# A change to a kernel

A Trainium2 kernel in raw Bass. Each change is traced through the code before it is run; then its result is given, and at the end why.

## The inputs

From the reference program:

~~~python
D_MODEL = 2048
BATCH = 1
SEQ = 256
DEPTH = 2
MIX_WIDTH = D_MODEL
HEAD_DIM = 128
ATTN_WIDTH = MIX_WIDTH // 2
N_HEADS = ATTN_WIDTH // HEAD_DIM
POOL_WIDTH = MIX_WIDTH - ATTN_WIDTH
POOL_WINDOWS = (2, 4, 8, 16)
N_POOL_GROUPS = len(POOL_WINDOWS)
POOL_GROUP = POOL_WIDTH // N_POOL_GROUPS
IN_WIDTH = 3 * ATTN_WIDTH + POOL_WIDTH
DILATED_CONFIGS = ((128, 1), (512, 4), (2048, 16))
Q_BLOCK = 64
ROPE_DIM = HEAD_DIM // 4
ROPE_THETA = 500000.0
D_FF = 4 * D_MODEL
EPS = 1e-6
NEG_BIG = -1e30
kernel_name = "hybrid_dilated_attn_multiscale_pool_encoder"
_drawn_inputs = setup_inputs
def setup_inputs(seed: int = 0) -> dict:
    key = jax.random.key(seed)
    ks = jax.random.split(key, 16)
    f32 = jnp.float32
    def gain(k, n):
        return 1.0 + 0.05 * jax.random.normal(k, (DEPTH, n), f32)
    x = jax.random.normal(ks[0], (BATCH, SEQ, D_MODEL), f32)
    positions = jnp.broadcast_to(jnp.arange(SEQ, dtype=jnp.int32), (BATCH, SEQ))
    return {
        "x": x,
        "positions": positions,
        "g_mix_pre": gain(ks[1], D_MODEL),
        "w_in": jax.random.normal(ks[2], (DEPTH, D_MODEL, IN_WIDTH), f32) * D_MODEL ** -0.5,
        "g_attn_out": gain(ks[3], ATTN_WIDTH),
        "w_pool": jax.random.normal(ks[4], (DEPTH, N_POOL_GROUPS, POOL_GROUP, POOL_GROUP), f32) * POOL_GROUP ** -0.5,
        "pool_scale": 1.0 + 0.1 * jax.random.normal(ks[5], (DEPTH, POOL_WIDTH), f32),
        "g_pool_out": gain(ks[6], POOL_WIDTH),
        "w_out": jax.random.normal(ks[7], (DEPTH, MIX_WIDTH, D_MODEL), f32) * MIX_WIDTH ** -0.5,
        "g_mix_post": gain(ks[8], D_MODEL),
        "g_ffn_pre": gain(ks[9], D_MODEL),
        "w_up": jax.random.normal(ks[10], (DEPTH, D_MODEL, D_FF), f32) * D_MODEL ** -0.5,
        "w_down": jax.random.normal(ks[11], (DEPTH, D_FF, D_MODEL), f32) * D_FF ** -0.5,
        "g_ffn_post": gain(ks[12], D_MODEL),
    }
def setup_inputs(seed=0):
    import zlib
    import numpy as np
    out = dict(_drawn_inputs(seed))
    spreads = {}
    factors = {}
    for name, (base, spread) in spreads.items():
        noise = np.random.default_rng([zlib.crc32(name.encode()), seed]).standard_normal(out[name].shape)
        drawn = base * np.exp(spread * noise) if base else spread * noise
        out[name] = __import__('jax').numpy.asarray(drawn.astype(out[name].dtype))
    for name, factor in factors.items():
        out[name] = (out[name] * factor).astype(out[name].dtype)
    return out
~~~

## The kernel

This version passes the check below. Parts that the changes do not touch are left out, as marked.

~~~python
import numpy as np
import concourse.bass as bass
from concourse import mybir
F32 = mybir.dt.float32
F32R = mybir.dt.float32r
I32 = mybir.dt.int32
ALU = mybir.AluOpType
ACT = mybir.ActivationFunctionType
AX = mybir.AxisListType
P = 128
D = 2048
SEQ = 256
DEPTH = 2
T = SEQ // P
HALF_W = D // 2
HEADS = HALF_W // 128
WINDOWS = (2, 4, 8, 16)
GROUP = HALF_W // len(WINDOWS)
D_FF = 4 * D
ROPE = 32
THETA = 500000.0
EPS = 1e-6
NEG_BIG = -1e30
CH = 512
KT = D // P
PAIRS = 4
FF_GROUPS = D_FF // D
UNITS_A = 8
CHUNKS = D // CH
# ... lines 30 to 33 left out
HU_LAYER = HU_F + FF_GROUPS * HU_GROUP
ACC_B1 = UNITS_A
# ... lines 36 to 65 stand in the diff
T_INIT = 2 * CHUNKS
def trunc_bits(v, bits):
    m, e = np.frexp(v)
    return float(np.ldexp(np.trunc(np.ldexp(m, bits)), int(e) - bits))
def build(nc, x_in, positions, g_mix_pre, w_in, g_attn_out, w_pool, pool_scale, g_pool_out,
# ... lines 71 to 73 left out
        at = top[0]
# ... lines 75 to 77 left out
    def at(name, shape, dtype, offset):
        return nc.alloc_sbuf_tensor_at(name, shape, dtype, offset=offset)
    def own(name, shape, dtype=F32):
        return at(name, shape, dtype, region(4 * int(np.prod(shape[1:]))))
# ... lines 82 to 92 left out
    o_sqsum = at("o_sqsum", [P, 2 * SEQ], F32, r_h + 14336)
    r_f = region(2 * 4 * KT * SEQ)
# ... lines 95 to 112 stand in the diff
    xg = at("xg", [P, XG_SLOTS, CH], F32, r_xg)
# ... lines 114 to 131 stand in the diff
    den = own("den", [P, HEADS, T])
    rden = own("rden", [P, HEADS, T])
    minus_half = own("minus_half", [P, 2])
    minus_one = own("minus_one", [P, 1])
    ones = own("ones", [P, 1])
# ... lines 137 to 141 left out
    acc_pair = [nc.alloc_psum_tensor(f"acc_pair{t}", [P, 2, CH], F32) for t in range(T)]
    acc_bank = [pair[:, 0, :] for pair in acc_pair]
    s_bank = [pair[:, 1, :] for pair in acc_pair]
    t_bank = [nc.alloc_psum_tensor(f"t_bank{n}", [P, CH], F32) for n in range(2)]
    o_bank = nc.alloc_psum_tensor("o_bank", [P, CH], F32)
    ssa_bank = nc.alloc_psum_tensor("ssa_bank", [P, CH], F32)
    sem = nc.alloc_semaphore
    gains_loaded, others_loaded, pos_loaded = (sem("gains_loaded"), sem("others_loaded"),
                                               sem("pos_loaded"))
# ... lines 151 to 157 stand in the diff
    acc_done = sem("acc_done")
    acc_free = [sem(f"acc_free{t}") for t in range(T)]
    tb_done = [sem(f"tb_done{n}") for n in range(2)]
    tb_free = [sem(f"tb_free{n}") for n in range(2)]
    x_ready, xg_ready = sem("x_ready"), sem("xg_ready")
# ... lines 163 to 177 stand in the diff
    o_done, o_squared, o_summed = sem("o_done"), sem("o_squared"), sem("o_summed")
    ssa_done = sem("ssa_done")
    def h_cols(t):
        return slice(t * P, (t + 1) * P)
    def c_cols(c):
        return slice(c * CH, (c + 1) * CH)
    ld = bass.ds
# ... lines 185 to 190 left out
    def result_stands(eng, t, result, hu):
        if t == 0:
            eng.wait_ge(acc_done, result + 1)
        else:
            eng.wait_ge(w_used, RING + PAIRS * hu + PAIRS)
    with nc.Block() as block:
        @block.sync
        def _(sp):
            x_rows = x_in[0].rearrange("(t p) d -> t p d", p=P)
            sp.dma_start(x[:, 0, 0:D // 2], x_rows[0][:, 0:D // 2]).then_inc(x_loaded[0], 16)
            def load_half(w, l, row, col, hu):
                for p in range(PAIRS):
                    sp.wait_ge(lo_made, hu * PAIRS + p + 1)
                    src = w[ld(l, 1), ld(row + p * 2 * P, 2 * P), ld(col, CH)]
                    sp.dma_start(raw[:, p, :].rearrange("p (k c) -> p k c", k=2),
                                 src.rearrange("a (k p) c -> p (a k) c", p=P)
                                 ).then_inc(raw_loaded[p], 16)
            def load_unit(w, l, row, col, hu):
                load_half(w, l, row, col, hu)
                load_half(w, l, row + HALF_W, col, hu + 1)
            def load_post_row(g, l):
                src = g[ld(l, 1), :].to_broadcast([P, D])
                sp.dma_start(post_row[:, :], src).then_inc(post_row_loaded, 16)
            def load_group(l, g):
                hu = l * HU_LAYER + HU_F + g * HU_GROUP
                with sp.Fori(0, CHUNKS) as u:
# ... lines 217 to 226 stand in the diff
                row += n
            sp.dma_start(pos_i[:, :], positions[0].rearrange("(t p) -> p t", p=P),
                         allow_slow_non_contiguous=True).then_inc(pos_loaded, 16)
# ... lines 230 to 245 stand in the diff
                with sp.Fori(0, CHUNKS) as c:
                    load_half(w_out, l, HALF_W, c * CH, hu + HU_B1 + c)
# ... lines 248 to 251 left out
                sp.wait_ge(post_ready, T_INIT + l * 4 * CHUNKS + 2 * CHUNKS)
# ... lines 253 to 255 left out
            for t in range(T):
                for c in range(CHUNKS):
                    sp.wait_ge(x_ready, 16 * DEPTH + t * CHUNKS + c + 1)
# ... lines 259 to 261 left out
        def _(pe):
# ... lines 263 to 337 left out
            pe.sem_inc(w_used, RING)
            for n in range(2):
                pe.sem_inc(acc_free[n], 1)
            pe.wait_ge(ident_made, 2)
            pe.wait_ge(gains_loaded, 16)
            pe.transpose(s_bank[0][:, 0:2 * KT], rows_mix[:, :], ident[0:2 * KT, 0:2 * KT]
# ... lines 344 to 351 stand in the diff
                a0 = l * ACC_LAYER
                xg0 = XG_SLOTS + l * XG_LAYER
                h_before = h_first_unit(l, 0)
                def first_before(n, p):
# ... lines 356 to 358 left out
                    if (n, p) == (1, 3):
                        if l < 1:
# ... lines 361 to 404 stand in the diff
                    for e in range(2):
# ... lines 406 to 413 stand in the diff
                                    t_bank[e][:, n * SEQ + t * P:n * SEQ + (t + 1) * P],
                                    proj[:, first_unit + h // 4, t, h_cols(h % 4)], ident[:, :])
                        tr.then_inc(tb_done[e], 1)
                def scores(c):
# ... lines 418 to 424 stand in the diff
                            mm = pe.matmul(s_bank[e][:, t * SEQ:(t + 1) * SEQ],
                                           qk_t[:, e, h_cols(t)], qk_t[:, e, SEQ:2 * SEQ],
                                           start=True, stop=True)
                        mm.then_inc(s_done, 1)
# ... lines 429 to 438 left out
                def mix_values(c):
                    if c == 0:
                        for t in range(T):
                            pe.wait_ge(acc_free[t], a0 + 8 + 1)
                    else:
                        pe.wait_ge(xg_ready, l * XG_LAYER + XG_O + c)
                        pe.wait_ge(o_squared, l * 4 + c)
                    for e in range(2):
                        h = 2 * c + e
                        pe.wait_ge(tb_free[e], l * 8 + 2 * c + 2)
                        for kt in range(T):
                            mm = pe.matmul(o_bank[:, e * SEQ:(e + 1) * SEQ],
                                           proj[:, 6 + h // 4, kt, h_cols(h % 4)],
                                           probs_t[:, e, kt, :], start=kt == 0, stop=kt == 1)
# ... lines 453 to 487 stand in the diff
                            pair(t, p, hu0 + HU_B1 + c, c % 2, f_hi, f_lo, 8, acc_bank[t],
                                 True, True, a0 + ACC_B1 + c)
# ... lines 490 to 561 left out
        def _(act):
            def split_hi(hu, half, which=range(PAIRS)):
                for p in which:
                    act.wait_ge(raw_loaded[p], hu * 16 + 16)
                    act.wait_ge(w_used, hu * PAIRS + p + 1)
                    act.copy(w_hi[:, half * PAIRS + p, :], raw[:, p, :]).then_inc(hi_made, 1)
# ... lines 568 to 573 left out
            def stationary_hi(i, dst, slot, k):
                act.wait_ge(xg_ready, i + 1)
                act.copy(dst, xg[:, slot, :].rearrange("p (k n) -> p k n", k=k)).then_inc(st_hi, 1)
# ... lines 577 to 582 left out
            def h_squares(l, h, t):
                for c in range(CHUNKS):
                    i = t * CHUNKS + c
                    act.wait_ge(x_ready, l * 16 + 8 * h + i + 1)
                    if h or i:
                        act.wait_ge(sq_done, l * SQ_LAYER + (0, SQ_H2)[h] + i)
                    act.activation(junk[:, :], x[:, t, c_cols(c)], ACT.Square,
                                   accum_out=ss_x[:, t, c:c + 1]).then_inc(sq_done, 1)
# ... lines 591 to 595 left out
            def take_proj(l, u, t):
                act.wait_ge(rstd_ready, T + l * RS_LAYER + RS_X1 + t + 1)
                result_stands(act, t, l * ACC_LAYER + u, l * HU_LAYER + u * 2 + 1)
                act.mul(proj_out(u, t), acc_bank[t][:, :], rstd[:, COL_X1 + t:COL_X1 + t + 1]
# ... lines 600 to 606 stand in the diff
                          ).then_inc(gains_loaded, 16)
            act.dma_start(x[:, 0, D // 2:], x_rows[0][:, D // 2:]).then_inc(x_loaded[1], 16)
            act.wait_ge(ones_made, 1)
            act.copy(warm[:, :], ones[:, :]).then_inc(warm_done, 1)
            act.wait_ge(gain_ready, 1)
# ... lines 612 to 618 left out
            for l in range(DEPTH):
                hu0 = l * HU_LAYER
                a0 = l * ACC_LAYER
                xg0 = l * XG_LAYER
                h_first_unit(l, 0, hu0)
                take_proj(l, 0, 0)
# ... lines 625 to 631 stand in the diff
                    take_proj(l, u, 1)
                if l < 1:
                    act.wait_ge(angle_ready, 1)
                    act.activation(sin_t[:, :, :], rt[0][:, :, :], ACT.Sin
# ... lines 636 to 661 stand in the diff
                        act.copy(qk_t[:, e, :], t_bank[e][:, :]).then_inc(tb_free[e], 1)
# ... lines 663 to 747 left out
                def turned_unit(g, u, hu):
                    turned_hi(g, u, 0)
                    split_hi(hu + 2, 0)
                    split_hi(hu + 3, 1)
                    turned_hi(g, u, 1)
# ... lines 753 to 794 left out
        def _(dve):
            def split_lo(hu, half, which=range(PAIRS)):
                for p in which:
                    dve.wait_ge(hi_made, hu * PAIRS + p + 1)
                    slot = half * PAIRS + p
                    dve.tensor_tensor(w_lo[:, slot, :], raw[:, p, :],
                                      w_hi[:, slot, :].bitcast(F32), ALU.subtract
                                      ).then_inc(lo_made, 1)
            def scaled(i, slot, bank, g, k):
                dve.wait_ge(st_lo, i + 1)
                dve.tensor_tensor(
                    xg[:, slot, :].rearrange("p (k n) -> p k n", k=k),
                    bank[:, :].rearrange("p (k n) -> p k n", k=k),
                    gain[:, g:g + k, None].to_broadcast([P, k, CH // k]), ALU.mult
                    ).then_inc(xg_ready, 1)
            def mean(col, src):
                dve.tensor_scalar(src, src, 1.0 / D, EPS, ALU.mult, ALU.add,
                                  accum_out=mean_sq[:, col:col + 1]).then_inc(mean_ready, 1)
            def add_posts(l, h, which):
                for i in which:
# ... lines 815 to 823 stand in the diff
                for i in which:
                    t, c = i // CHUNKS, i % CHUNKS
                    g = (G_MIX, G_FFN)[h] + 4 * c
                    for n in range(2):
                        dve.wait_ge(h_hi_made, h_pair(l, h, i) + 2)
                        for j in (2 * n, 2 * n + 1):
                            lo = dve.scalar_tensor_tensor(
# ... lines 831 to 834 left out
                        lo.then_inc(h_lo_made, 1)
# ... lines 836 to 859 left out
            dve.wait_ge(gain_ready, 1)
            dve.wait_ge(x_loaded[1], 16)
            dve.sem_inc(x_ready, 2)
# ... lines 863 to 871 left out
            dve.sem_inc(x_ready, 4)
# ... lines 873 to 890 stand in the diff
                a0 = l * ACC_LAYER
                xg0 = l * XG_LAYER
                if l > 0:
                    h_first_unit(l, 0, hu0)
# ... lines 895 to 905 stand in the diff
                    qk = proj[:, 2:6, t, :].rearrange("p u (h d) -> p u h d", d=P)
# ... lines 907 to 912 left out
                    for n, (a, b) in enumerate(((x1, cs), (x2, sn), (x2, cs), (x1, sn))):
                        dve.tensor_tensor(rope_tmp[:, n], a, b, ALU.mult).then_inc(rope_step, 1)
                    dve.wait_ge(rope_step, step + 4)
                    dve.tensor_tensor(x1, rope_tmp[:, 0], rope_tmp[:, 1], ALU.subtract
                                      ).then_inc(rope_step, 1)
# ... lines 918 to 947 stand in the diff
                        dve.wait_ge(s_done, l * HEADS + h + 1)
                        if c > 0:
                            dve.wait_ge(tb_done[e], l * TB_LAYER + TB_QK + 2 * c)
                        dve.scalar_tensor_tensor(
                            probs[:, e].rearrange("p t n -> p (t n)"), s_bank[e][:, :],
                            float(P) ** -0.5, bias[:, :, :].rearrange("p t n -> p (t n)"),
                            ALU.mult, ALU.add).then_inc(score_ready, 1)
# ... lines 955 to 1055 left out
                def group(g, first, last):
                    hu = hu0 + HU_F + g * HU_GROUP
                    def turned_unit(u):
                        turned_square(g, u, 0)
                        split_lo(hu + u * 2 + 2, 0, (0,))
                        turned_lo(g, u, 0)
                        split_lo(hu + u * 2 + 2, 0, (1, 2, 3))
                        split_lo(hu + u * 2 + 3, 1, (0, 1, 2))
                        turned_square(g, u, 1)
                        split_lo(hu + u * 2 + 3, 1, (3,))
                        turned_lo(g, u, 1)
# ... lines 1067 to 1075 left out
                    if first:
                        dve.wait_ge(rstd_ready, T + l * RS_LAYER + RS_X2 + T)
# ... lines 1078 to 1081 left out
                        down_sum(g, c, 1, first)
                    if not last:
# ... lines 1084 to 1090 stand in the diff
                    down_sum(g, c, 0, first)
                    mean_post(SQ_F, ff_order(0, c), COL_POST2, 0)
                    add_posts(l + 1, 0, range(4))
                    if l < DEPTH - 1:
                        dve.wait_ge(gain_ready, 4 + 2 * l + 2)
# ... lines 1096 to 1101 stand in the diff
                        split_lo(hu + HU_GROUP + 1, 1, (0,))
                    mean_post(SQ_F, ff_order(1, c), COL_POST2, 1)
# ... lines 1104 to 1113 left out
        def _(pool):
            def stationary_lo(i, hi, lo, slot, k):
                pool.wait_ge(st_hi, i + 1)
                pool.tensor_tensor(lo, xg[:, slot, :].rearrange("p (k n) -> p k n", k=k),
                                   hi.bitcast(F32), ALU.subtract).then_inc(st_lo, 1)
# ... lines 1119 to 1126 left out
            def post_gain(l, h, t, c):
                pool.wait_ge(sq_done, l * SQ_LAYER + (SQ_F, SQ_B2)[h]
                             + (ff_order, mix_order)[h](t, c) + 1)
                part = acc[:, t, c_cols(c)]
                pool.tensor_tensor(part, part, post_row[:, c_cols(c)], ALU.mult
                                   ).then_inc(post_ready, 1)
# ... lines 1133 to 1143 left out
            def step(ins):
                steps[0] += 1
                ins.then_inc(table_step, 1)
                pool.wait_ge(table_step, steps[0])
# ... lines 1148 to 1196 left out
            def bias_table():
# ... lines 1198 to 1214 left out
                for n in (2, 3):
                    step(pool.tensor_scalar(m, c, float(n), float(np.log(n)), ALU.is_equal,
# ... lines 1217 to 1256 stand in the diff
                                  f_lo[:, 2 * c:2 * c + 2, :], c % 2, 2)
                root(l, RS_A, COL_A, 2)
# ... lines 1259 to 1268 left out
                for c in range(CHUNKS - 1):
                    for t in range(T):
                        post_gain(l, 0, t, c)
# ... lines 1272 to 1278 stand in the diff
    import concourse.bacc as bacc
# ... lines 1280 to 1291 left out
~~~

## The check

Each version is built for the chip and then run in the instruction-level simulator with its race detector on. The run must end, and the outputs must be finite and agree with the reference within bounds. A version can fail by a data race, a semaphore race, a deadlock, NaN or inf, wrong values, a read of memory that it has not written, or a refusal by the build. The simulator fills memory that was never written with NaN and refuses most reads of bytes that still belong to an earlier tile.

## Change 1, to the kernel above

~~~diff
--- before.py
+++ after.py
@@ -36,30 +36,25 @@
 ACC_B2 = ACC_B1 + CHUNKS
 ACC_F = ACC_B2 + CHUNKS
 ACC_LAYER = ACC_F + FF_GROUPS * 2 * CHUNKS
-TB_Y = 4
-TB_QK = 6
-TB_H2 = 14
-TB_F = 18
+TB_QK = 4
+TB_H2 = 12
+TB_F = 16
 TB_LAYER = TB_F + 1
-XG_Y = 0
-XG_O = 4
-XG_LAYER = 8
-SQ_Y = 8
-SQ_B2 = 10
-SQ_H2 = 18
-SQ_F = 26
-SQ_LAYER = 34
+XG_O = 0
+XG_LAYER = 4
+SQ_B2 = 8
+SQ_H2 = 16
+SQ_F = 24
+SQ_LAYER = 32
 RS_X1, RS_P, RS_A, RS_POST1, RS_X2, RS_POST2 = 0, 2, 3, 4, 6, 8
 RS_LAYER = 10
 COL_X1, COL_P, COL_A, COL_POST1, COL_X2, COL_POST2 = 0, 2, 4, 6, 8, 10
-G_MIX, G_FFN, G_ATTN, G_POOL, G_LAYER = 0, 16, 32, 40, 48
-Y_ORDER = [(0, 0), (1, 0), (0, 1), (1, 1)]
+G_MIX, G_FFN, G_ATTN, G_POOL, G_SCALE, G_LAYER = 0, 16, 32, 40, 48, 56
 def mix_order(t, c):
     return 4 * (c // 2) + 2 * t + c % 2
 def ff_order(t, c):
     return 2 * c + t
-BAND = P + max(WINDOWS) // 2
-BAND_AT = SEQ - BAND
+EDGE = max(WINDOWS) // 2
 RING = 2 * PAIRS
 RAW = PAIRS
 XG_SLOTS = 2
@@ -95,18 +90,22 @@
     f_hi = at("f_hi", [P, KT, SEQ], F32R, r_f)
     f_lo = at("f_lo", [P, KT, SEQ], F32R, r_f + 4 * KT * SEQ)
     w_pool_s = at("w_pool_s", [P, len(WINDOWS) * 2, GROUP], F32, r_f)
-    scale_row = at("scale_row", [P, HALF_W], F32, r_f + 4 * KT * SEQ)
+    r_u = r_f + 4 * 8 * SEQ
+    wide_row = SEQ + 2 * EDGE
+    u_sum = [at(f"u_sum{n}", [P, 2, wide_row], F32, r_u + 8 * wide_row * n) for n in range(2)]
+    rstd_row = at("rstd_row", [P, SEQ], F32, r_u + 16 * wide_row)
+    u_t = at("u_t", [P, 8, wide_row], F32, r_u + 16 * wide_row + 4 * SEQ)
+    y_sq = at("y_sq", [P, 2, 2 * SEQ], F32, r_f + 4 * KT * SEQ)
+    y_sum = at("y_sum", [P, 2 * SEQ], F32, r_f + 4 * KT * SEQ + 16 * SEQ)
     r_acc = region(4 * T * D)
     acc = at("acc", [P, T, D], F32, r_acc)
     pooled_t = at("pooled_t", [P, 2 * len(WINDOWS), SEQ], F32, r_acc)
-    tmp_i = at("tmp_i", [P, T, SEQ], I32, r_acc)
-    tmp = [at(f"tmp{n}", [P, T, SEQ], F32, r_acc + 2048 * (n + 1)) for n in range(3)]
+    tmp_i = at("tmp_i", [P, T, SEQ], I32, r_acc + 4 * D)
+    tmp = [at(f"tmp{n}", [P, T, SEQ], F32, r_acc + 4 * D + 2048 * (n + 1)) for n in range(3)]
     r_qkv = region(4 * 6 * T * CH)
     assert r_qkv == r_acc + 4 * T * D
     proj = at("proj", [P, UNITS_A, T, CH], F32, r_acc + 4 * D)
-    y = at("y", [P, 2, T, CH], F32, r_acc + 4 * D)
     junk = at("junk", [P, CH], F32, r_qkv + 4 * T * CH)
-    junk_y = at("junk_y", [P, 2, CH], F32, r_acc)
     act_f = at("act_f", [P, T, CH], F32, r_qkv)
     post_row = own("post_row", [P, D])
     r_xg = region(4 * XG_SLOTS * CH)
@@ -114,18 +113,17 @@
     rope_tmp = at("rope_tmp", [P, 4, 4, 4, ROPE // 2], F32, r_xg)
     ident = own("ident", [P, P])
     bias = own("bias", [P, T, SEQ])
-    band = own("band", [P, len(WINDOWS), T, BAND])
+    over_count = own("over_count", [P, len(WINDOWS), SEQ])
     rows_mix = at("rows_mix", [2 * KT, P], F32, r_f)
-    rows_others = at("rows_others", [4 * KT, P], F32, r_f + 4 * P)
+    rows_others = at("rows_others", [5 * KT, P], F32, r_f + 4 * P)
     gains_d = own("gains_d", [P, 2, DEPTH + 1, KT])
-    gains_half = own("gains_half", [P, 2, DEPTH + 1, KT // 2])
+    gains_half = own("gains_half", [P, 3, DEPTH + 1, KT // 2])
     gain = own("gain", [P, G_LAYER])
     cos_t = own("cos_t", [P, T, ROPE // 2])
     sin_t = own("sin_t", [P, T, ROPE // 2])
     pos_i = own("pos_i", [P, T], I32)
     ss_x = own("ss_x", [P, T, CHUNKS])
     ss_post = own("ss_post", [P, T, CHUNKS])
-    ss_p = own("ss_p", [P, T])
     mean_sq = own("mean_sq", [P, 12])
     rstd = own("rstd", [P, 12])
     neg_max = own("neg_max", [P, HEADS, T])
@@ -151,7 +149,7 @@
     ones_made, warm_done = sem("ones_made"), sem("warm_done")
     x_loaded = [sem(f"x_loaded{n}") for n in range(3)]
     raw_loaded = [sem(f"raw_loaded{p}") for p in range(RAW)]
-    pool_w_loaded, scale_loaded = sem("pool_w_loaded"), sem("scale_loaded")
+    pool_w_loaded = sem("pool_w_loaded")
     post_row_loaded = sem("post_row_loaded")
     stored = sem("stored")
     hi_made, lo_made, w_used = sem("hi_made"), sem("lo_made"), sem("w_used")
@@ -163,15 +161,17 @@
     st_hi, st_lo = sem("st_hi"), sem("st_lo")
     h_hi_made, h_lo_made = sem("h_hi_made"), sem("h_lo_made")
     sq_done, mean_ready, rstd_ready = sem("sq_done"), sem("mean_ready"), sem("rstd_ready")
-    post_ready = sem("post_ready")
+    post_ready, last_ready = sem("post_ready"), sem("last_ready")
     f_ready, fhi_made, flo_made = sem("f_ready"), sem("fhi_made"), sem("flo_made")
     setup_done, gains_turned, gains_ready, gain_ready = (sem("setup_done"), sem("gains_turned"),
                                                          sem("gains_ready"), sem("gain_ready"))
-    ident_made, table_step, band_ready, bias_ready = (sem("ident_made"), sem("table_step"),
-                                                      sem("band_ready"), sem("bias_ready"))
+    ident_made, table_step, count_ready, bias_ready = (sem("ident_made"), sem("table_step"),
+                                                      sem("count_ready"), sem("bias_ready"))
     angle_ready, rope_table_ready = sem("angle_ready"), sem("rope_table_ready")
-    pooled_done, pooled_ready, y_done, y_ready = (sem("pooled_done"), sem("pooled_ready"),
-                                                  sem("y_done"), sem("y_ready"))
+    row_done, row_ready = sem("row_done"), sem("row_ready")
+    u_step, pooled_ready, y_done = sem("u_step"), sem("pooled_ready"), sem("y_done")
+    y_squared, y_hi_made, y_lo_made = sem("y_squared"), sem("y_hi_made"), sem("y_lo_made")
+    y_summed, ssy_done = sem("y_summed"), sem("ssy_done")
     rope_step = sem("rope_step")
     s_done, score_ready, max_ready = sem("s_done"), sem("score_ready"), sem("max_ready")
     exp_done, rden_ready, prob_ready = sem("exp_done"), sem("rden_ready"), sem("prob_ready")
@@ -217,10 +217,10 @@
                     load_unit(w_up, l, 0, g * D + u * CH, hu + u * 2)
                 with sp.Fori(0, CHUNKS) as c:
                     load_unit(w_down, l, g * D, c * CH, hu + 2 * CHUNKS + c * 2)
-            load_half(w_in, 0, 0, 3 * HALF_W, 0)
+            load_half(w_in, 0, 0, 0, 0)
             sp.dma_start(x[:, 1, :], x_rows[1]).then_inc(x_loaded[2], 16)
             row = 0
-            for g in (g_ffn_pre, g_attn_out, g_pool_out):
+            for g in (g_ffn_pre, g_attn_out, g_pool_out, pool_scale):
                 n = DEPTH * g.shape[1] // P
                 sp.dma_start(rows_others[row:row + n, :], g.rearrange("l (k p) -> (l k) p", p=P)
                              ).then_inc(others_loaded, 16)
@@ -230,16 +230,15 @@
             for l in range(DEPTH):
                 hu = l * HU_LAYER
                 if l > 0:
-                    load_half(w_in, l, 0, 3 * HALF_W, hu)
-                load_half(w_in, l, HALF_W, 3 * HALF_W, hu + 1)
-                load_unit(w_in, l, 0, 3 * HALF_W + CH, hu + 2)
+                    load_half(w_in, l, 0, 0, hu)
+                load_half(w_in, l, HALF_W, 0, hu + 1)
+                load_unit(w_in, l, 0, 3 * HALF_W, hu + 2)
                 sp.wait_ge(acc_done, l * ACC_LAYER + 1)
                 sp.dma_start(w_pool_s[:, :, :],
                              w_pool[ld(l, 1)].rearrange("a g (c p) d -> p (a g c) d", p=P)
                              ).then_inc(pool_w_loaded, 16)
-                sp.dma_start(scale_row[:, :], pool_scale[ld(l, 1), :].to_broadcast([P, HALF_W])
-                             ).then_inc(scale_loaded, 16)
-                with sp.Fori(0, 6) as u:
+                load_unit(w_in, l, 0, 3 * HALF_W + CH, hu + 4)
+                with sp.Fori(1, 6) as u:
                     load_unit(w_in, l, 0, u * CH, hu + 4 + u * 2)
                 sp.wait_ge(post_ready, T_INIT + l * 4 * CHUNKS)
                 load_post_row(g_mix_post, l)
@@ -344,8 +343,8 @@
                          ).then_inc(gains_turned, 1)
             h_turns(0, 0, (0, 1))
             def others_turn():
-                pe.wait_ge(others_loaded, 16 * 3)
-                pe.transpose(s_bank[1][:, 0:4 * KT], rows_others[:, :], ident[0:4 * KT, 0:4 * KT]
+                pe.wait_ge(others_loaded, 16 * 4)
+                pe.transpose(s_bank[1][:, 0:5 * KT], rows_others[:, :], ident[0:5 * KT, 0:5 * KT]
                              ).then_inc(gains_turned, 1)
             for l in range(DEPTH):
                 hu0 = l * HU_LAYER
@@ -361,44 +360,36 @@
                             others_turn()
                     h_before(n, p)
                 unit(hu0, a0, h_hi, h_lo, first_before)
-                with pe.Fori(1, 6) as u:
+                def spread_rstd(n, p):
+                    if (n, p) == (0, 2):
+                        pe.wait_ge(rstd_ready, T + l * RS_LAYER + RS_X1 + T)
+                        for t in range(T):
+                            mm = pe.matmul(o_bank[:, h_cols(t)],
+                                           rstd[:, COL_X1 + t:COL_X1 + t + 1].to_broadcast([P, P]),
+                                           ident[:, :], start=True, stop=True)
+                        mm.then_inc(row_done, 1)
+                turned_unit(hu0 + 2, a0 + 1)
+                turned_unit(hu0 + 4, a0 + 2, spread_rstd)
+                with pe.Fori(3, 6) as u:
                     unit(hu0 + u * 2, a0 + u, h_hi, h_lo)
-                def pooled(g):
+                def pool_out(g):
+                    pe.wait_ge(pooled_ready, l * 4 + 4)
                     if g >= 2:
-                        pe.wait_ge(pooled_ready, l * 4 + g - 1)
-                    for ct in range(2):
-                        ch = g * GROUP + ct * P
-                        src = [proj[:, ch // CH, t, ch % CH:ch % CH + P] for t in range(T)]
-                        dst = s_bank[g % 2]
-                        o = ct * SEQ
-                        pe.matmul(dst[:, o:o + BAND], src[0], band[:, g, 0, :],
-                                  start=True, stop=False)
-                        pe.matmul(dst[:, o + BAND_AT:o + BAND], src[1],
-                                  band[:, g, 1, 0:BAND - BAND_AT], start=False, stop=True)
-                        mm = pe.matmul(dst[:, o + BAND:o + SEQ], src[1],
-                                       band[:, g, 1, BAND - BAND_AT:BAND], start=True, stop=True)
-                    mm.then_inc(pooled_done, 1)
-                def pool_out(g):
-                    pe.wait_ge(pooled_ready, l * 4 + g + 1)
-                    if g < 2:
-                        pe.wait_ge(pooled_ready, l * 4 + g + 3)
-                    else:
-                        pe.wait_ge(y_ready, l * 4 + g - 1)
+                        pe.wait_ge(y_lo_made, l * 4 + g - 1)
+                    for m in range(2):
+                        for ct in range(2):
+                            mm = pe.matmul(s_bank[g % 2][:, m * SEQ:(m + 1) * SEQ],
+                                           w_pool_s[:, 2 * g + ct, m * P:(m + 1) * P],
+                                           pooled_t[:, 2 * g + ct, :], start=ct == 0, stop=ct == 1)
+                    mm.then_inc(y_done, 1)
+                def sum_y():
+                    pe.wait_ge(y_summed, l * 4 + 4)
                     for t in range(T):
-                        for ct in range(2):
-                            mm = pe.matmul(s_bank[g % 2][:, t * GROUP:(t + 1) * GROUP],
-                                           pooled_t[:, 2 * g + ct, h_cols(t)],
-                                           w_pool_s[:, 2 * g + ct, :], start=ct == 0, stop=ct == 1)
-                    mm.then_inc(y_done, 1)
-                def y_turn(i):
-                    t, c = Y_ORDER[i]
-                    pe.wait_ge(y_ready, l * 4 + 2 * c + 2)
-                    if i >= 2:
-                        pe.wait_ge(xg_ready, l * XG_LAYER + XG_Y + i - 1)
-                    for j in range(4):
-                        tr = pe.transpose(t_bank[i % 2][:, h_cols(j)],
-                                          y[:, c, t, h_cols(j)], ident[:, :])
-                    tr.then_inc(tb_done[i % 2], 1)
+                        for m in range(2):
+                            mm = pe.matmul(ssa_bank[:, T + t:T + t + 1],
+                                           y_sum[:, m * SEQ + t * P:m * SEQ + (t + 1) * P],
+                                           ones[:, :], start=m == 0, stop=m == 1)
+                    mm.then_inc(ssy_done, 1)
                 def turn_qk(c):
                     if c == 0:
                         pe.wait_ge(rope_step, l * 12 + 12)
@@ -406,8 +397,6 @@
                         h = 2 * c + e
                         if c > 0:
                             pe.wait_ge(tb_free[e], l * 8 + 2 * c)
-                        else:
-                            pe.wait_ge(xg_ready, l * XG_LAYER + XG_Y + 3 + e)
                         for n, first_unit in enumerate((2, 4)):
                             for t in range(T):
                                 tr = pe.transpose(
@@ -418,7 +407,7 @@
                     for e in range(2):
                         pe.wait_ge(tb_free[e], l * 8 + 2 * c + 1)
                         if c == 0:
-                            pe.wait_ge(y_ready, l * 4 + 3 + e)
+                            pe.wait_ge(y_lo_made, l * 4 + 3 + e)
                         else:
                             pe.wait_ge(score_ready, l * HEADS + 2 * c + e - 1)
                         for t in range(T):
@@ -453,35 +442,22 @@
                     mm.then_inc(o_done, 1)
                 def with_v0(n, p):
                     if (n, p) == (0, 2):
-                        for t in range(T):
-                            pe.wait_ge(acc_free[t], a0 + 2 + 1)
-                        pe.wait_ge(band_ready, 1)
-                        pooled(0)
-                        pooled(1)
-                    if (n, p) == (1, 2):
-                        pooled(2)
-                        pooled(3)
-                    if (n, p) == (2, 2):
                         pe.wait_ge(pool_w_loaded, l * 16 + 16)
                         pool_out(0)
                         pool_out(1)
-                    if (n, p) == (3, 2):
+                    if (n, p) == (2, 2):
                         pool_out(2)
                         pool_out(3)
                 def with_v1(n, p):
-                    if (n, p) == (0, 2):
-                        y_turn(0)
-                        y_turn(1)
                     if (n, p) == (1, 2):
-                        y_turn(2)
-                        y_turn(3)
+                        sum_y()
                     if (n, p) == (2, 2):
                         turn_qk(0)
                     if (n, p) == (3, 0):
                         scores(0)
                 unit(hu0 + 12, a0 + 6, h_hi, h_lo, with_v0)
                 unit(hu0 + 14, a0 + 7, h_hi, h_lo, with_v1)
-                pe.wait_ge(st_lo, xg0 + XG_O)
+                pe.wait_ge(y_lo_made, l * 4 + 4)
                 for c in range(CHUNKS):
                     for t in range(T):
                         for p in range(PAIRS):
@@ -600,7 +576,7 @@
                         ).then_inc(acc_free[t], 1)
             def proj_out(u, t):
                 if isinstance(u, int):
-                    return proj[:, u, t, :]
+                    return proj[:, max(u, 2), t, :]
                 return proj[:, ld(u, 1), t, :].rearrange("p a c -> p (a c)")
             x_rows = x_in[0].rearrange("(t p) d -> t p d", p=P)
             act.dma_start(rows_mix[:, :], g_mix_pre.rearrange("l (k p) -> (l k) p", p=P)
@@ -625,7 +601,13 @@
                 split_hi(hu0 + 2, 0)
                 split_hi(hu0 + 3, 1)
                 take_proj(l, 0, 1)
-                with act.Fori(1, 6) as u:
+                split_hi(hu0 + 4, 0)
+                split_hi(hu0 + 5, 1)
+                act.wait_ge(row_done, l + 1)
+                act.copy(rstd_row[:, :], o_bank[:, 0:SEQ]).then_inc(row_ready, 1)
+                split_hi(hu0 + 6, 0)
+                split_hi(hu0 + 7, 1)
+                with act.Fori(3, 6) as u:
                     take_proj(l, u, 0)
                     split_hi(hu0 + u * 2 + 2, 0)
                     split_hi(hu0 + u * 2 + 3, 1)
@@ -636,26 +618,29 @@
                                    ).then_inc(rope_table_ready, 1)
                     act.activation(cos_t[:, :, :], rt[1][:, :, :], ACT.Sin
                                    ).then_inc(rope_table_ready, 1)
-                def take_pooled(g):
-                    act.wait_ge(pooled_done, l * 4 + g + 1)
-                    act.copy(pooled_t[:, 2 * g:2 * g + 2, :],
-                             s_bank[g % 2][:, :].rearrange("p (c n) -> p c n", c=2)
-                             ).then_inc(pooled_ready, 1)
-                for g in range(4):
-                    take_pooled(g)
+                def y_parts(g):
+                    act.wait_ge(y_done, l * 4 + g + 1)
+                    if g >= 2:
+                        act.wait_ge(y_summed, l * 4 + g - 1)
+                    for m in range(2):
+                        col = G_SCALE + 2 * g + m
+                        sq = act.activation(y_sq[:, g % 2, m * SEQ:(m + 1) * SEQ],
+                                            s_bank[g % 2][:, m * SEQ:(m + 1) * SEQ], ACT.Square,
+                                            scale=gain[:, col:col + 1])
+                    sq.then_inc(y_squared, 1)
+                    for m in range(2):
+                        col = G_POOL + 2 * g + m
+                        hi = act.mul(f_hi[:, 8 + 2 * g + m, :],
+                                     s_bank[g % 2][:, m * SEQ:(m + 1) * SEQ], gain[:, col:col + 1])
+                    hi.then_inc(y_hi_made, 1)
+                y_parts(0)
+                y_parts(1)
                 take_proj(l, 6, 0)
                 split_hi(hu0 + 14, 0)
+                y_parts(2)
+                y_parts(3)
                 split_hi(hu0 + 15, 1)
                 take_proj(l, 6, 1)
-                act.wait_ge(y_ready, l * 4 + 4)
-                for t in range(T):
-                    act.wait_ge(sq_done, l * SQ_LAYER + SQ_Y + t)
-                    act.activation(junk_y[:, :, :], y[:, :, t, :], ACT.Square,
-                                   accum_out=ss_p[:, t:t + 1]).then_inc(sq_done, 1)
-                for i in range(4):
-                    t, c = Y_ORDER[i]
-                    stationary_hi(xg0 + XG_Y + i,
-                                  f_hi[:, 8 + 4 * c:12 + 4 * c, h_cols(t)], i % 2, 4)
                 def take_qk(c):
                     for e in range(2):
                         act.wait_ge(tb_done[e], l * TB_LAYER + TB_QK + 2 * c + 1)
@@ -815,9 +800,15 @@
                     t, c = i // CHUNKS, i % CHUNKS
                     col = (COL_POST2, COL_POST1)[h] + t
                     dve.wait_ge(rstd_ready, l * RS_LAYER + h * (RS_POST1 + T) + t + 1)
-                    dve.wait_ge(post_ready, l * 4 * CHUNKS + h * (2 * CHUNKS)
-                                + (ff_order, mix_order)[h](t, c) + 1)
-                    dve.scalar_tensor_tensor(x[:, t, c_cols(c)], acc[:, t, c_cols(c)],
+                    if (l, h, i) == (DEPTH, 0, 2 * CHUNKS - 1):
+                        dve.wait_ge(last_ready, 1)
+                    else:
+                        dve.wait_ge(post_ready, l * 4 * CHUNKS + h * (2 * CHUNKS)
+                                    + (ff_order, mix_order)[h](t, c) + 1)
+                    part = acc[:, t, c_cols(c)]
+                    if (l, h, i) == (DEPTH, 0, 2 * CHUNKS - 1):
+                        part = act_f[:, 0, :]
+                    dve.scalar_tensor_tensor(x[:, t, c_cols(c)], part,
                                              rstd[:, col:col + 1], x[:, t, c_cols(c)],
                                              ALU.mult, ALU.add).then_inc(x_ready, 1)
             def h_chunks(l, h, which):
@@ -873,18 +864,23 @@
             h_first_unit(0, 0, 0, False)
             dve.wait_ge(gains_turned, 2)
             half = KT // 2
-            for at_col, n, src in ((G_FFN, KT, 0), (G_ATTN, half, 2 * KT), (G_POOL, half, 3 * KT)):
+            for at_col, n, src in ((G_FFN, KT, 0), (G_ATTN, half, 2 * KT)):
                 dve.tensor_copy(gain[:, at_col:at_col + n], s_bank[1][:, src:src + n]
                                 ).then_inc(gain_ready, 1)
             dve.tensor_copy(gains_d[:, 1, 0:DEPTH, :],
                             s_bank[1][:, 0:2 * KT].rearrange("p (l k) -> p l k", l=DEPTH)
                             ).then_inc(gains_ready, 1)
-            for n in range(2):
-                src = s_bank[1][:, (2 + n) * KT:(3 + n) * KT]
-                dve.tensor_copy(gains_half[:, n, 0:DEPTH, :],
-                                src.rearrange("p (l k) -> p l k", l=DEPTH)).then_inc(gains_ready, 1)
+            def half_rows(n):
+                return s_bank[1][:, (2 + n) * KT:(3 + n) * KT].rearrange("p (l k) -> p l k", l=DEPTH)
+            for n in (0, 2):
+                dve.tensor_copy(gains_half[:, n, 0:DEPTH, :], half_rows(n)).then_inc(gains_ready, 1)
+            dve.wait_ge(gains_ready, 4)
+            dve.tensor_tensor(gains_half[:, 1, 0:DEPTH, :], half_rows(1),
+                              gains_half[:, 2, 0:DEPTH, :], ALU.mult).then_inc(gains_ready, 1)
+            dve.wait_ge(gains_ready, 5)
+            dve.tensor_copy(gain[:, G_POOL:G_LAYER].rearrange("p (y k) -> p y k", y=2),
+                            gains_half[:, 1:3, 0, :]).then_inc(gain_ready, 1)
             dve.wait_ge(gain_ready, 4)
-            dve.wait_ge(gains_ready, 4)
             dve.wait_ge(setup_done, 3)
             for l in range(DEPTH):
                 hu0 = l * HU_LAYER
@@ -895,11 +891,54 @@
                 split_lo(hu0 + 2, 0)
                 mean_x(l, 0, 1)
                 split_lo(hu0 + 3, 1)
-                with dve.Fori(1, 6) as u:
-                    split_lo(hu0 + u * 2 + 2, 0)
-                    split_lo(hu0 + u * 2 + 3, 1)
+                steps = [l * 24]
+                def u_do(ins):
+                    steps[0] += 1
+                    ins.then_inc(u_step, 1)
+                    dve.wait_ge(u_step, steps[0])
+                def turned_u(pos, b):
+                    g = 2 * (pos - 1) + b
+                    result_stands(dve, b, a0 + pos, hu0 + 2 * pos + 1)
+                    dve.tensor_reduce(u_t[:, 2 * g:2 * g + 2, EDGE:EDGE + SEQ],
+                                      acc_pair[b][:, :, :].rearrange("p k (s n) -> p k n s", s=2),
+                                      AX.X, ALU.add).then_inc(acc_free[b], 1)
+                def pool_rows(g):
+                    u = u_t[:, 2 * g:2 * g + 2, :]
+                    inner = u[:, :, EDGE:EDGE + SEQ]
+                    dve.wait_ge(acc_free[g % 2], 1 + a0 + 1 + g // 2 + 1)
+                    dve.wait_ge(row_ready, l + 1)
+                    u_do(dve.tensor_tensor(inner, inner,
+                                           rstd_row[:, None, :].to_broadcast([P, 2, SEQ]), ALU.mult))
+                    lo, hi, now = 0, wide_row, u
+                    for n in range(g + 1):
+                        near, far = ((1, 0), (1, 1), (2, 2), (4, 4))[n]
+                        lo, hi = lo + near, hi - far
+                        nxt = u_sum[n % 2]
+                        u_do(dve.tensor_tensor(nxt[:, :, lo:hi], now[:, :, lo - near:hi - near],
+                                               now[:, :, lo + far:hi + far], ALU.add))
+                        now = nxt
+                    part = pooled_t[:, 2 * g:2 * g + 2, :]
+                    u_do(dve.tensor_tensor(part, now[:, :, EDGE:EDGE + SEQ],
+                                           over_count[:, g, None, :].to_broadcast([P, 2, SEQ]),
+                                           ALU.mult))
+                    dve.tensor_tensor(part, part, inner, ALU.subtract).then_inc(pooled_ready, 1)
+                u_do(dve.memset(u_t[:, :, 0:EDGE], 0.0))
+                u_do(dve.memset(u_t[:, :, EDGE + SEQ:], 0.0))
+                for pos in (1, 2):
+                    turned_u(pos, 0)
+                    split_lo(hu0 + pos * 2 + 2, 0)
+                    split_lo(hu0 + pos * 2 + 3, 1, (0, 1, 2))
+                    turned_u(pos, 1)
+                    split_lo(hu0 + pos * 2 + 3, 1, (3,))
+                if l < 1:
+                    dve.wait_ge(count_ready, 1)
+                for pos, which in ((3, (0, 1)), (4, (2,)), (5, (3,))):
+                    for g in which:
+                        pool_rows(g)
+                    split_lo(hu0 + pos * 2 + 2, 0)
+                    split_lo(hu0 + pos * 2 + 3, 1)
                 dve.wait_ge(rope_table_ready, 2)
-                dve.wait_ge(st_lo, xg0 + XG_Y + XG_SLOTS)
+                dve.wait_ge(st_lo, xg0 + XG_O + XG_SLOTS)
                 hr = ROPE // 2
                 for t in range(T):
                     dve.wait_ge(acc_free[t], 1 + a0 + 6)
@@ -918,30 +957,30 @@
                     dve.tensor_tensor(x2, rope_tmp[:, 2], rope_tmp[:, 3], ALU.add
                                       ).then_inc(rope_step, 1)
                 dve.wait_ge(rope_step, l * 12 + 12)
-                def scale_pooled(g):
-                    dve.wait_ge(y_done, l * 4 + g + 1)
-                    row = scale_row[:, g * GROUP:(g + 1) * GROUP]
-                    dve.tensor_tensor(y[:, g // 2, :, (g % 2) * GROUP:(g % 2 + 1) * GROUP],
-                                      s_bank[g % 2][:, :].rearrange("p (t n) -> p t n", t=T),
-                                      row[:, None, :].to_broadcast([P, T, GROUP]), ALU.mult
-                                      ).then_inc(y_ready, 1)
-                dve.wait_ge(scale_loaded, l * 16 + 16)
-                split_lo(hu0 + 14, 0, (0, 1))
-                scale_pooled(0)
-                scale_pooled(1)
-                split_lo(hu0 + 14, 0, (2, 3))
-                split_lo(hu0 + 15, 1, (0, 1))
-                scale_pooled(2)
-                scale_pooled(3)
-                split_lo(hu0 + 15, 1, (2, 3))
-                for i in range(4):
-                    t, c = Y_ORDER[i]
-                    dve.wait_ge(tb_done[i % 2], l * TB_LAYER + TB_Y + i // 2 + 1)
-                    scaled(xg0 + XG_Y + i, i % 2, t_bank[i % 2], G_POOL + 4 * c, 4)
-                for t in range(T):
-                    dve.wait_ge(sq_done, l * SQ_LAYER + SQ_Y + t + 1)
-                dve.tensor_scalar(mean_sq[:, COL_P:COL_P + 2], ss_p[:, :], 1.0 / HALF_W, EPS,
-                                  ALU.mult, ALU.add).then_inc(mean_ready, 1)
+                def y_rest(g):
+                    dve.wait_ge(y_hi_made, l * 4 + g + 1)
+                    for m in range(2):
+                        col = G_POOL + 2 * g + m
+                        lo = dve.scalar_tensor_tensor(
+                            f_lo[:, 8 + 2 * g + m, :], s_bank[g % 2][:, m * SEQ:(m + 1) * SEQ],
+                            gain[:, col:col + 1], f_hi[:, 8 + 2 * g + m, :].bitcast(F32),
+                            ALU.mult, ALU.subtract)
+                    lo.then_inc(y_lo_made, 1)
+                    if g == 0:
+                        dve.tensor_copy(y_sum[:, :], y_sq[:, 0, :]).then_inc(y_summed, 1)
+                    else:
+                        dve.wait_ge(y_summed, l * 4 + g)
+                        dve.tensor_tensor(y_sum[:, :], y_sum[:, :], y_sq[:, g % 2, :], ALU.add
+                                          ).then_inc(y_summed, 1)
+                y_rest(0)
+                y_rest(1)
+                split_lo(hu0 + 14, 0)
+                y_rest(2)
+                y_rest(3)
+                split_lo(hu0 + 15, 1)
+                dve.wait_ge(ssy_done, l + 1)
+                dve.tensor_scalar(mean_sq[:, COL_P:COL_P + 2], ssa_bank[:, T:2 * T],
+                                  1.0 / HALF_W, EPS, ALU.mult, ALU.add).then_inc(mean_ready, 1)
                 def masked_scores(c):
                     for e in range(2):
                         h = 2 * c + e
@@ -1084,7 +1123,7 @@
                         return
                     c = CHUNKS - 1
                     for src, at_col in ((gains_d, G_MIX), (gains_half, G_ATTN)):
-                        n = 2 * src.shape[3]
+                        n = src.shape[1] * src.shape[3]
                         dve.tensor_copy(gain[:, at_col:at_col + n],
                                         src[:, :, ld(l + 1, 1), :].rearrange("p y a k -> p (y a) k")
                                         ).then_inc(gain_ready, 1)
@@ -1096,6 +1135,10 @@
                         h_chunks(l + 1, 0, (0, 1))
                         split_lo(hu + HU_GROUP, 0, (0, 1))
                     down_sum(g, c, 1, first)
+                    if l == DEPTH - 1:
+                        dve.wait_ge(acc_free[1], 1 + a0 + ACC_F + g * 8 + CHUNKS + c + 1)
+                        dve.tensor_tensor(act_f[:, 0, :], acc[:, 1, c_cols(c)],
+                                          post_row[:, c_cols(c)], ALU.mult).then_inc(last_ready, 1)
                     if l < DEPTH - 1:
                         split_lo(hu + HU_GROUP, 0, (2, 3))
                         h_chunks(l + 1, 0, (2,))
@@ -1217,40 +1260,24 @@
                                             ALU.mult))
                     step(pool.tensor_tensor(b, b, m, ALU.add))
                 pool.sem_inc(bias_ready, 1)
-            def band_table():
-                eye = tmp[0][:, :, 0:BAND]
-                row = tmp[1][:, 0, :]
-                step(pool.memset(eye, 0.0))
-                step(pool.affine_select(eye, eye, [[BAND_AT - P, T], [1, BAND]], ALU.not_equal, 1.0,
-                                        base=0, channel_multiplier=-1))
+            def count_rows():
                 for n, w in enumerate(WINDOWS):
                     h = w // 2
+                    row = over_count[:, n, :]
                     step(pool.memset(row, 1.0 / w))
                     for i in range(h):
                         step(pool.memset(row[:, i:i + 1], 1.0 / (i + h)))
                     for i in range(SEQ - h + 1, SEQ):
                         step(pool.memset(row[:, i:i + 1], 1.0 / (SEQ - i + h)))
-                    for jt in range(T):
-                        b = band[:, n, jt, :]
-                        at_i = jt * (BAND_AT - P)
-                        step(pool.affine_select(b, row[:, jt * BAND_AT:jt * BAND_AT + BAND],
-                                                [[-1, BAND]], ALU.is_ge, 0.0, base=h - at_i,
-                                                channel_multiplier=1))
-                        step(pool.affine_select(b, b, [[1, BAND]], ALU.is_ge, 0.0,
-                                                base=at_i + h - 1, channel_multiplier=-1))
-                        step(pool.tensor_tensor(b, b, eye[:, jt, :], ALU.subtract))
-                pool.sem_inc(band_ready, 1)
+                pool.sem_inc(count_ready, 1)
             for l in range(DEPTH):
                 xg0 = l * XG_LAYER
+                if l < 1:
+                    count_rows()
                 h_first_unit(l, 0)
                 if l < 1:
                     rope_tables()
                     bias_table()
-                    band_table()
-                for i in range(4):
-                    t, c = Y_ORDER[i]
-                    stationary_lo(xg0 + XG_Y + i, f_hi[:, 8 + 4 * c:12 + 4 * c, h_cols(t)],
-                                  f_lo[:, 8 + 4 * c:12 + 4 * c, h_cols(t)], i % 2, 4)
                 root(l, RS_P, COL_P, 2)
                 for c in range(CHUNKS):
                     stationary_lo(xg0 + XG_O + c, f_hi[:, 2 * c:2 * c + 2, :],
@@ -1272,7 +1299,8 @@
                 root(l, RS_POST2, COL_POST2)
                 post_gain(l, 0, 0, CHUNKS - 1)
                 root(l, RS_POST2 + 1, COL_POST2 + 1)
-                post_gain(l, 0, 1, CHUNKS - 1)
+                if l < DEPTH - 1:
+                    post_gain(l, 0, 1, CHUNKS - 1)
 _INS = ("x", "positions", "g_mix_pre", "w_in", "g_attn_out", "w_pool", "pool_scale", "g_pool_out",
         "w_out", "g_mix_post", "g_ffn_pre", "w_up", "w_down", "g_ffn_post")
 def kernel(**inputs):
~~~

### Trace

1. Hunks in order.
- Constants: TB loses 2 a layer, XG 4, SQ 2; adds G_SCALE, G_LAYER 56, EDGE 8.
- Layout: u_sum, rstd_row, u_t, y_sq, y_sum in the r_f region; tmp moves to r_acc + 8192; y, junk_y, scale_row go.
- over_count replaces band; rows_others has 80 rows; gains_half has 3 rows; ss_p goes.
- Semaphores: scale_loaded, band_ready, y_ready, pooled_done go; last_ready, count_ready, row_done, row_ready, u_step, y_squared, y_hi_made, y_lo_made, y_summed, ssy_done come.
- SP: load order q0, u0, u1, q1, k0, k1, v0, v1; pool_scale as rows.
- PE: turned units at positions 1 and 2, spread_rstd, new pool_out, sum_y; y_turn and pooled go.
- ACT: proj slot max(u, 2), rstd_row copy, y_parts.
- DVE: gains setup, turned_u, pool_rows, y_rest, ssa_bank mean, last post product.
- Pool: count_rows first; y stationaries and the last post_gain go.

2. Bytes, relative to r_f. w_pool_s 0..8192. wide_row = 272. u_sum0 8192..10368, u_sum1 ..12544, rstd_row 12544..13568, u_t 13568..22272. y_sq 16384..20480, y_sum 20480..22528. f_hi[8:16] is 8192..16384, f_lo[8:16] is 24576..32768. So y_parts overwrites u_sum, rstd_row and u_t. Does a pool_rows read still run? `pe.wait_ge(pooled_ready, l * 4 + 4)` stands in every pool_out, and y_parts waits for y_done, so all four pool_rows are over. Closed.

3. Relative to r_acc: pooled_t 0..8192; tmp_i and tmp 8192..16384, which is proj units 0 and 1; unit 2 starts at 16384. `proj_out` sends position 0 to slot 2, positions 3..7 to slots 3..7, so slots 0 and 1 are unwritten while Pool builds its tables. SP's `Fori(1, 6)` loads u = 1..5 as half units hu+6..hu+15, matching PE positions 3..7. Slots 2,3 = q, 4,5 = k, 6,7 = v, as turn_qk's (2, 4) wants.

4. Gains. Rows: 32 + 16 + 16 + 16 = 80 = 5 * KT, four DMAs, wait 16 * 4. gains_ready: the old wait of 4 covered one earlier increment plus three; the new code has one earlier, the G_FFN one and two halves = 4, then 5. gain_ready: one earlier, two copies, one combined = 4. The copy for the next layer is 3 * 8 = 24 columns, 32..56. Sound.

5. The turned units write s_bank, where the gains lay. Could PE overwrite s_bank[1] before DVE has read it? The lo splits for hu0+2 come after these reads on DVE, and acc_free[1] comes from take_proj, which needs rstd_ready of t = 1, from mean_x(l, 0, 1), also after them on DVE. The matmul order inside turned_unit is left out, but the acc_free route closes it if it guards both banks of the pair, which the omitted lines decide.

6. spread_rstd: out[m, n] = sum over k of rstd[k] * ident[k, n] = rstd[n], the row wanted. Its two start=True matmuls take separate columns of o_bank; by the Trainium skill's PSUM page the second clears bits, not data. ACT waits for row_done before the copy, and DVE for row_ready. Does ACT's wait block PE? Position 2 needs hu0+4 and hu0+5, split by ACT before that wait. Closed.

7. Window sums. g = 0: x-1, x. g = 1: x-2..x+1. g = 2: x-4..x+3. g = 3: x-8..x+7, valid columns 8..265, covering 8..264. Every slice stays inside 0..272 and inside the preceding valid range. Counts i + h and SEQ - i + h agree with the removed band. The edges are zeroed by the two memsets. acc_free for g = 0 asks 1+1+0+1 = 3: one initial, positions 0 and 1. Good values in layer 0.

8. Counts of u_step. `steps = [l * 24]`, and `u_do` does `steps[0] += 1`, `ins.then_inc(u_step, 1)`, `dve.wait_ge(u_step, steps[0])`. Calls in a layer: two memsets. Then pool_rows(g): one product with rstd_row, g + 1 sums, one product with over_count, so 3, 4, 5, 6 = 18. The last instruction, `dve.tensor_tensor(part, part, inner, ALU.subtract).then_inc(pooled_ready, 1)`, raises pooled_ready, not u_step. Total 20 a layer.

9. Is there another increment of u_step making 24? The name is new with this change, so unprinted old lines cannot use it, and all printed uses are in u_do. turned_u raises acc_free. Each of the loops `(3, (0, 1)), (4, (2,)), (5, (3,))` visits its g once: 0, 1, 2, 3. So 20 stands; 24 would need the four subtractions too.

10. Run it. Layer 0: steps 1..20, u_step 1..20, every wait is met. Layer 1: steps starts at 24. The first memset makes steps 25; its increment makes u_step 21; the wait asks for 25. The next increments lie behind this wait on the same DVE queue. DVE never goes on. It owes turned_u(1, 0) and the lo splits of hu0+4, so PE, ACT and SP stop behind it.

11. Anything earlier, in layer 0? y_parts(2) waits y_summed 1, given by y_rest(0). pool_out(2) at (2, 2) of position 6 waits y_lo_made 1, from y_rest(0), which needs only y_hi_made 1 and rope work fed by take_proj of position 5. split_hi(hu0+14) follows take_proj(6, 0), reached because PE is not blocked. sum_y needs y_summed 4; DVE reads ssa_bank only after ssy_done. scores(0) waits y_lo_made 3 + e, the last reader of s_bank[e]. No cycle and no unordered access appears.

12. f_lo[0:2] overwrites y_sq: Pool's write follows st_hi, which follows DVE's xg_ready, issued after y_rest(3) and the wait on ssy_done. y_sum is likewise read out before ssy_done. st_lo for rope asks 2 in layer 0 and 6 in layer 1, reached by 2 + 4. TB, SQ and XG offsets drop by exactly the removed events.

13. The final product into act_f with last_ready lies in layer 1's end, never reached.

14. Weighing: layer 0 traces clean. Certain on every schedule is the wait for u_step 25 with a value of 21 at the start of layer 1's u_t memsets. A refusal of the step-0 stationary operand of spread_rstd is a rival, and the Trainium skill does not say it is illegal. The forecast is a hang.

Verdict before the run: it deadlocks (chance of passing: 3 in 100).

### Result

The version deadlocked.

~~~text
DeadlockException: Deadlock detected!
simulate(): machine quiescent with 12 timeline(s) still parked — deadlock:
  Core 0: DVE waits for an instruction of its own.
  The program has branches, so an instruction said to be still to come may never run.
  Core 0: DVE is stuck at I-11392 (Memset, kernel.py:926): u_step (Sem151) is 21 and must be >= 25. DVE I-11392 (Memset, kernel.py:926) would add 1, but DVE is stuck at it; 18 more instructions would add to it.
  Core 0: ACT is stuck at I-9063 (EventSemaphore, just before kernel.py:543): raw_loaded0 (Sem108) is 1488 and must be >= 1504. SP I-768 (DMACopy, kernel.py:205) would add 16, but SP is stuck at it; 12 more instructions would add to it.
  Core 0: PE is stuck at I-4863 (EventSemaphore, just before kernel.py:307): acc_free0 (Sem119) is 50 and must be >= 51. ACT I-9115 (Activation, kernel.py:575) would add 1, but
~~~

## Trying a fix

Steps 8 to 10 found this fault. The message's u_step of 21 and its bound of 25 are the 20 increments of layer 0 plus the first memset's one, against `steps = [l * 24]` plus one. The parked waits on raw_loaded0 and acc_free0 stand behind that DVE wait.

~~~diff
--- before.py
+++ after.py
@@ -892,5 +892,5 @@
                 mean_x(l, 0, 1)
                 split_lo(hu0 + 3, 1)
-                steps = [l * 24]
+                steps = [l * 20]
                 def u_do(ins):
                     steps[0] += 1
~~~

Layer 0 leaves u_step at 20, two memsets and 3 + 4 + 5 + 6 in pool_rows, so layer 1 waits for 21 to 40 and each wait is met by its own increment. Layer 0 ran through without a race report. What remains is layer 1's first full run: the reuse of the u_t bytes after f_lo, the offsets of the other semaphores, the last product into act_f, and the values, none of which the first run reached. Chance of passing: 77 in 100.

The patched version passed the check.

The pass confirms the base and that layer 1 runs on to correct outputs; the patched version was not run on a chip. The patch cures the fault, adds no order and gives up nothing. The forecast's "none of which the first run reached" is false in part: layer 1's first memset into `u_t` had already run, since `u_step` had counted it.

## Why change 1 failed

The rule comes from the code: a wait target must be reachable from increments, of any engine, that do not themselves depend on that wait. Only the DVE raises `u_step`, so here they must precede the wait on the DVE's queue. Before the change `u_step` and its base did not exist, as the PE did the pooling with `band`. On a chip the DVE would wait for ever too: VectorE's queue is strict FIFO by the Trainium skill's TensorE page, so no later increment can overtake.

The trace in hindsight. The forecast of a hang was right, and by the real cause; steps 8 to 10 decided it and hold. Step 5 rested on left-out lines, the matmul and wait order inside `turned_unit`. The pass of the patched version, which differs only in the base, closes that doubt and the legality doubt of step 14 about the `spread_rstd` operand, for the build and simulator only.

To carry over. When a change adds a semaphore whose wait targets restart from a per-layer base, count the increments one layer really makes, leaving out instructions that raise another semaphore, and compare with the base at the start of layer 1.
